# A change to a kernel

A Trainium2 kernel in Tile. Each change is traced through the code before it is run; then its result is given, and at the end why.

## The inputs

From the reference program:

~~~python
D_MODEL = 1024
BATCH = 1
SEQ = 1024
DEPTH = 1
N_META = 16
CHUNK = 64
META_PAD = (-N_META) % CHUNK
DN_HEADS = 8
DN_DK = 128
DN_DV = 128
DN_QK = DN_HEADS * DN_DK
DN_VW = DN_HEADS * DN_DV
DN_CONV = 5
SC_WIDTH = 1024
SC_CONV = 3
D_FF = -(-8 * D_MODEL // (3 * 256)) * 256
RMS_EPS = 1e-6
L2_EPS = 1e-6
SPLIT_SIZES = [DN_QK, DN_QK, DN_VW, DN_VW, 2 * DN_HEADS, 2 * DN_HEADS,
               SC_WIDTH, SC_WIDTH, SC_WIDTH, D_MODEL, D_MODEL]
W_IN_COLS = sum(SPLIT_SIZES)
SPLIT_POINTS = list(np.cumsum(SPLIT_SIZES)[:-1].tolist())
kernel_name = "hybrid_deltanet_shortconv_encoder"
_drawn_inputs = setup_inputs
def setup_inputs(seed: int = 0) -> dict:
    key = jax.random.key(seed)
    ks = jax.random.split(key, 20)
    f32 = jnp.float32
    def nrm(k, shape, scale):
        return jax.random.normal(k, shape, f32) * scale
    x = jax.random.normal(ks[0], (BATCH, SEQ, D_MODEL), f32)
    meta_tokens = nrm(ks[1], (N_META, D_MODEL), 1.0)
    norm1_w = 1.0 + nrm(ks[2], (DEPTH, D_MODEL), 0.02)
    w_in = nrm(ks[3], (DEPTH, D_MODEL, W_IN_COLS), D_MODEL ** -0.5)
    dn_conv_w = nrm(ks[4], (DEPTH, DN_CONV, DN_QK * 2 + DN_VW), DN_CONV ** -0.5)
    A_log = jnp.log(jax.random.uniform(ks[5], (DEPTH, 2, DN_HEADS), f32, 1.0, 16.0))
    dt = jnp.exp(jax.random.uniform(ks[6], (DEPTH, 2, DN_HEADS), f32, np.log(1e-3), np.log(1e-1)))
    dt_bias = dt + jnp.log(-jnp.expm1(-dt))
    dn_norm_w = 1.0 + nrm(ks[7], (DEPTH, DN_DV), 0.02)
    sc_conv_w = nrm(ks[8], (DEPTH, SC_CONV, SC_WIDTH), SC_CONV ** -0.5)
    w_branch_dn = nrm(ks[9], (DEPTH, DN_VW, D_MODEL), DN_VW ** -0.5)
    w_branch_sc = nrm(ks[10], (DEPTH, SC_WIDTH, D_MODEL), SC_WIDTH ** -0.5)
    w_out = nrm(ks[11], (DEPTH, D_MODEL, D_MODEL), D_MODEL ** -0.5)
    norm2_w = 1.0 + nrm(ks[12], (DEPTH, D_MODEL), 0.02)
    w_gate_up = nrm(ks[13], (DEPTH, D_MODEL, 2 * D_FF), D_MODEL ** -0.5)
    w_down = nrm(ks[14], (DEPTH, D_FF, D_MODEL), D_FF ** -0.5)
    final_norm_w = 1.0 + nrm(ks[15], (D_MODEL,), 0.02)
    return {"x": x, "meta_tokens": meta_tokens, "norm1_w": norm1_w, "w_in": w_in,
            "dn_conv_w": dn_conv_w, "A_log": A_log, "dt_bias": dt_bias, "dn_norm_w": dn_norm_w,
            "sc_conv_w": sc_conv_w, "w_branch_dn": w_branch_dn, "w_branch_sc": w_branch_sc,
            "w_out": w_out, "norm2_w": norm2_w, "w_gate_up": w_gate_up, "w_down": w_down,
            "final_norm_w": final_norm_w}
def setup_inputs(seed=0):
    import zlib
    import numpy as np
    out = dict(_drawn_inputs(seed))
    spreads = {}
    factors = {'meta_tokens': 3.73,
     'norm1_w': 2.724,
     'dn_norm_w': 29.639,
     'norm2_w': 13.373,
     'final_norm_w': 8.189}
    for name, (base, spread) in spreads.items():
        noise = np.random.default_rng([zlib.crc32(name.encode()), seed]).standard_normal(out[name].shape)
        drawn = base * np.exp(spread * noise) if base else spread * noise
        out[name] = __import__('jax').numpy.asarray(drawn.astype(out[name].dtype))
    for name, factor in factors.items():
        out[name] = (out[name] * factor).astype(out[name].dtype)
    return out
~~~

## The kernel

This version passes the check below. Parts that the changes do not touch are left out, as marked.

~~~python
from contextlib import ExitStack
import concourse.bass as bass
import concourse.tile as tile
from concourse import mybir
from concourse.masks import make_identity
from concourse._compat import with_exitstack
F32 = mybir.dt.float32
F32R = mybir.dt.float32r
I32 = mybir.dt.int32
AF = mybir.ActivationFunctionType
ALU = mybir.AluOpType
PSUM = bass.MemoryType.PSUM
MARKS = {}
def mk(label, r):
    MARKS[r.ins.name] = label
DRAM = bass.MemoryType.DRAM
P = 128
D = 1024
KT = 8
SEQ = 1024
META = 16
L = SEQ + META
H = 8
NC = 8
FF = 2816
NF = FF // P
EPS = 1e-6
NEG = -1e30
OQ, OK, OV, OZ, OBA, OSB, OSC, OSX, OGA, OGB = (
    0, 1024, 2048, 3072, 4096, 4128, 5152, 6176, 7200, 8224)
@with_exitstack
def encoder_layer(ctx: ExitStack, tc: tile.TileContext, x, meta, norm1_w, w_in,
# ... lines 33 to 36 left out
    w_in, w_bdn, w_bsc, w_out, w_gu, w_down = (
        w_in[0], w_bdn[0], w_bsc[0], w_out[0], w_gu[0], w_down[0])
    def tap(name, src):
        if dbg and name in dbg:
            nc.sync.dma_start(dbg[name], src)
    keep = ctx.enter_context(tc.tile_pool(name="keep", bufs=1))
    wp = ctx.enter_context(tc.tile_pool(name="wp", bufs=2))
    s4p = ctx.enter_context(tc.tile_pool(name="s4p", bufs=4))
    ap_ = ctx.enter_context(tc.tile_pool(name="ap", bufs=1))
    ps = ctx.enter_context(tc.tile_pool(name="ps", bufs=3, space=PSUM))
    dr = ctx.enter_context(tc.tile_pool(name="dr", bufs=1, space=DRAM))
    cnt = {"n": 0}
    def uid(s):
        cnt["n"] += 1
        return f"{s}_{cnt['n']}"
    def s4(n=1040):
        return s4p.tile([P, 1044], F32, tag="s4", name=uid("s4"))[:, :n]
    def psm():
        return ps.tile([P, 512], F32, tag="m", name=uid("pm"), bufs=3)
    def psd():
        return ps.tile([P, 512], F32, tag="d", name=uid("pd"), bufs=5)
    rot = {"i": 0}
    def psany():
        rot["i"] += 1
        return psm() if rot["i"] % 8 < 3 else psd()
    ident = keep.tile([P, P], F32, name="ident")
    make_identity(nc, ident)
    mm = nc.tensor.matmul
    def split(hi, lo, src):
        nc.scalar.copy(hi, src)
        nc.vector.tensor_tensor(out=lo, in0=src, in1=hi.bitcast(F32), op=ALU.subtract)
    def wload(src, c0, n=P):
        raw = wp.tile([P, KT, P], F32, tag="raw", name=uid("raw"))
        wh = wp.tile([P, KT, P], F32R, tag="wh", name=uid("wh"))
        wl = wp.tile([P, KT, P], F32R, tag="wl", name=uid("wl"))
        nc.sync.dma_start(raw[:, :, :n], src[:, c0:c0 + n].rearrange("(k p) c -> p k c", p=P))
        split(wh[:, :, :n], wl[:, :, :n], raw[:, :, :n])
        return wh, wl
    def wrows(src, r0):
        raw = wp.tile([P, KT * P], F32, tag="raw", name=uid("raw"))
        wh = wp.tile([P, KT * P], F32R, tag="wh", name=uid("wh"))
        wl = wp.tile([P, KT * P], F32R, tag="wl", name=uid("wl"))
        nc.sync.dma_start(raw, src[r0:r0 + P, :])
        split(wh, wl, raw)
        return wh, wl
    def dense(po, w, xx, t0, n, m=P):
        wh, wl = w
        xh, xl = xx
        for k in range(KT):
            mm(po[:m, :n], wh[:, k, :m], xh[:, k, t0:t0 + n], start=(k == 0), stop=False)
            mm(po[:m, :n], wh[:, k, :m], xl[:, k, t0:t0 + n], start=False, stop=False)
            mm(po[:m, :n], wl[:, k, :m], xh[:, k, t0:t0 + n], start=False, stop=(k == KT - 1))
    def rsqrt(y, a, tmp):
        nc.vector.tensor_scalar(out=y.bitcast(I32), in0=a.bitcast(I32), scalar1=1, scalar2=None,
                                op0=ALU.logical_shift_right)
        nc.vector.tensor_scalar(out=y.bitcast(I32), in0=y.bitcast(I32), scalar1=-1,
                                scalar2=0x5F3759DF, op0=ALU.mult, op1=ALU.add)
        for _ in range(3):
            nc.vector.tensor_tensor(out=tmp, in0=y, in1=y, op=ALU.mult)
            nc.vector.scalar_tensor_tensor(out=tmp, in0=tmp, scalar=-0.5, in1=a,
                                           op0=ALU.mult, op1=ALU.mult)
            nc.vector.scalar_tensor_tensor(out=y, in0=tmp, scalar=1.5, in1=y,
                                           op0=ALU.add, op1=ALU.mult)
    def rms_scale(pool, src, p, tag):
        junk = s4(D)
        ss = pool.tile([P, 3], F32, tag=tag, name=uid(tag), bufs=3)
        nc.scalar.activation(junk[:p], src, AF.Square, accum_out=ss[:p, 0:1])
        nc.vector.tensor_scalar(out=ss[:p, 0:1], in0=ss[:p, 0:1], scalar1=1.0 / D, scalar2=EPS,
                                op0=ALU.mult, op1=ALU.add)
        rsqrt(ss[:p, 1:2], ss[:p, 0:1], ss[:p, 2:3])
        return ss[:p, 1:2]
    def norm_T(src, p, rs, wrow, xx, t0):
        hn = s4(D)
        nc.vector.scalar_tensor_tensor(out=hn[:p], in0=src, scalar=rs, in1=wrow[:p],
                                       op0=ALU.mult, op1=ALU.mult)
        xh, xl = xx
        for g in range(2):
            pt = psany().rearrange("p (k t) -> p k t", k=4)
            for k in range(4):
                kk = 4 * g + k
                nc.tensor.transpose(pt[:, k, :p], hn[:p, kk * P:(kk + 1) * P], ident[:p, :p])
            split(xh[:, 4 * g:4 * g + 4, t0:t0 + p], xl[:, 4 * g:4 * g + 4, t0:t0 + p], pt[:, :, :p])
    p_d = [dr.tile([P, SEQ], F32, name=f"p_d{i}") for i in range(KT)]
    ta_d = [dr.tile([P, SEQ], F32, name=f"ta_d{i}") for i in range(KT)]
    tb_d = [dr.tile([P, SEQ], F32, name=f"tb_d{i}") for i in range(KT)]
    o_d = [dr.tile([P, SEQ], F32, name=f"o_d{i}") for i in range(KT)]
    xn_d = [dr.tile([P, D], F32, name=f"xn_d{i}") for i in range(KT)]
    cols = keep.tile([P, 25], F32, name="cols")
    hx = (ap_.tile([P, KT, L], F32R, tag="ah", name="hTh"),
          ap_.tile([P, KT, L], F32R, tag="al", name="hTl"))
    ph1 = ctx.enter_context(ExitStack())
    c1 = ph1.enter_context(tc.tile_pool(name="c1", bufs=1))
    with tc.tile_pool(name="st", bufs=1) as st:
        w1row = st.tile([P, D], F32, name="w1row")
        nc.sync.dma_start(w1row, norm1_w[0:1, :].broadcast_to([P, D]))
        for t in range(9):
            p = P if t < 8 else META
            xr = s4(D)
            if t == 0:
                nc.sync.dma_start(xr[:META], meta)
                nc.sync.dma_start(xr[META:P], x[0:P - META])
            else:
                nc.sync.dma_start(xr[:p], x[P * t - META:P * t - META + p])
            rs = rms_scale(st, xr[:p], p, "ss")
            norm_T(xr[:p], p, rs, w1row, hx, P * t)
        rows = st.tile([P, 2, P], F32, name="rows")
        nc.sync.dma_start(rows[:120, 0], dn_conv_w[0].rearrange("k (t p) -> (k t) p", p=P))
        nc.sync.dma_start(rows[:24, 1], sc_conv_w[0].rearrange("k (t p) -> (k t) p", p=P))
        nc.sync.dma_start(rows[24:25, 1], dn_norm_w)
        wc = c1.tile([P, 5, 24], F32, name="wc")
        pt = psd()
        nc.tensor.transpose(pt[:, :120], rows[:120, 0], ident[:120, :120])
        nc.scalar.mul(wc.rearrange("p k t -> p (k t)"), pt[:, :120], 0.5)
        pt = psd()
        nc.tensor.transpose(pt[:, :25], rows[:25, 1], ident[:25, :25])
        nc.scalar.copy(cols[:, :24], pt[:, :24])
        nc.scalar.mul(cols[:, 24:25], pt[:, 24:25], 0.5)
        def tri(name, diag, up, pool):
            m = pool.tile([P, P], F32, name=name)
            nc.gpsimd.memset(m, 1.0)
            s = 1 if up else -1
            nc.gpsimd.affine_select(out=m, in_=m, compare_op=ALU.is_ge if diag else ALU.is_gt,
                                    fill=0.0, base=0, pattern=[[s, P]], channel_multiplier=-s)
            return m
        U = [tri("Uf", True, True, st), tri("Ub", True, False, st)]
        E_ = [tri("Ef", False, False, st), tri("Eb", False, True, st)]
        ones = st.tile([P, P], F32, name="ones")
        nc.gpsimd.memset(ones, 1.0)
        U2 = [st.tile([P, P], F32, name="U2f"), st.tile([P, P], F32, name="U2b")]
# ... lines 166 to 172 left out
        for d in range(2):
            m = c1.tile([P, P], F32, name=f"mask{d}")
# ... lines 175 to 178 left out
        for t0, n in ((0, 348), (348, 346), (694, 346)):
# ... lines 180 to 182 left out
        BA = st.tile([P, 9, 32], F32, name="BA")
        nc.vector.memset(BA, 0.0)
        pt = psd()
# ... lines 186 to 188 left out
        pt = psd()
        nc.tensor.transpose(pt[:META, :32], bas[:32, 0:META], ident[:32, :32])
        nc.vector.tensor_copy(BA[:META, 8, :], pt[:META, :32])
        beta = c1.tile([P, 9, 16], F32, name="beta")
        nc.scalar.activation(beta, BA[:, :, 0:16], AF.Tanh, scale=0.5)
        nc.vector.tensor_scalar(out=beta, in0=beta, scalar1=0.5, scalar2=0.5, op0=ALU.mult, op1=ALU.add)
        dtb = st.tile([P, 16], F32, name="dtb")
        alg = st.tile([P, 16], F32, name="alg")
# ... lines 197 to 200 left out
        a_ = st.tile([P, 9, 16], F32, name="a_")
        nc.vector.tensor_tensor(out=a_, in0=BA[:, :, 16:32], in1=dtb.unsqueeze(1).broadcast_to([P, 9, 16]), op=ALU.add)
        e_ = st.tile([P, 9, 16], F32, name="e_")
# ... lines 204 to 206 left out
        z_ = st.tile([P, 9, 16], F32, name="z_")
# ... lines 208 to 210 left out
        z2 = st.tile([P, 9, 16], F32, name="z2")
        nc.vector.tensor_tensor(out=z2, in0=z_, in1=z_, op=ALU.mult)
        sr = st.tile([P, 9, 16], F32, name="sr")
# ... lines 214 to 218 left out
        g = st.tile([P, 9, 16], F32, name="g")
# ... lines 220 to 225 left out
        negG2 = c1.tile([P, 9, 16], F32, name="negG2")
        negEG = c1.tile([P, 9, 16], F32, name="negEG")
        ed = c1.tile([P, 9, 16], F32, name="ed")
        eGl = c1.tile([P, 9, 16], F32, name="eGl")
        grow = dr.tile([2, 9, 8, P], F32, name="grow")
        erow = dr.tile([2, 8, 8, P], F32, name="erow")
        for d in range(2):
# ... lines 233 to 242 left out
            gc = st.tile([P, 9, 8], F32, name=f"gc{d}")
            nc.vector.tensor_copy(gc, gd)
            gcf = gc.rearrange("p c h -> p (c h)")
            pr = psd()
            mm(pr[:72, 0:P], gcf, U2[d], start=True, stop=True)
            mm(pr[:64, P:2 * P], gcf[:, :64], U[d], start=True, stop=True)
            rr = st.tile([P, 2, P], F32, name=f"rr{d}")
# ... lines 250 to 252 left out
            nc.sync.dma_start(erow[d].rearrange("c h i -> (c h) i"), rr[:64, 1])
        nc.vector.tensor_scalar(out=negEG, in0=negEG, scalar1=-1.0, scalar2=None, op0=ALU.mult)
        Dm = c1.tile([META, 8, META], F32, name="Dm")
        nc.sync.dma_start(Dm, grow[0:1, 8, :, 0:META].broadcast_to([META, 8, META]))
        nc.vector.tensor_tensor(out=Dm, in0=Dm, in1=mask[0][:META, :META].unsqueeze(1).broadcast_to([META, 8, META]), op=ALU.add)
        for h in range(H):
            nc.scalar.activation(Dm[:, h], Dm[:, h], AF.Exp, bias=negG2[:META, 8, h:h + 1])
    dn = ph1.enter_context(tc.tile_pool(name="dn", bufs=1))
    def conv_silu(raw, col, dst):
        acc = dn.tile([P, 1044], F32, tag="sb", name=uid("acc"), bufs=3)[:, :L]
        nc.vector.tensor_scalar(out=acc, in0=raw[:, 0:L], scalar1=wc[:, 0, col:col + 1], scalar2=None, op0=ALU.mult)
        for t in range(1, 5):
            nc.vector.scalar_tensor_tensor(out=acc, in0=raw[:, t:t + L], scalar=wc[:, t, col:col + 1], in1=acc,
                                           op0=ALU.mult, op1=ALU.add)
        th = s4(L)
        nc.scalar.activation(th, acc, AF.Tanh)
        mk(f'silu{col}',nc.vector.scalar_tensor_tensor(out=dst, in0=th, scalar=1.0, in1=acc, op0=ALU.add, op1=ALU.mult))
    def proj_qkv(h):
        kq = dn.tile([P, 2, L], F32, tag="kq", name=uid("kq"), bufs=2)
        vT = dn.tile([P, 1044], F32, tag="sb", name=uid("vT"), bufs=3)[:, :L]
        for off, col, dst in ((OK, 8 + h, kq[:, 0]), (OQ, h, kq[:, 1]), (OV, 16 + h, vT)):
            w = wload(w_in, off + h * P)
            lab=f'h{h} proj{off//1024}'
            raw = s4(1044)
            nc.gpsimd.memset(raw[:, 0:2], 0.0)
            nc.gpsimd.memset(raw[:, L + 2:L + 4], 0.0)
            for t0, n in ((0, 348), (348, 346), (694, 346)):
                po = psm()
                dense(po, w, hx, t0, n)
                mk(lab,nc.scalar.copy(raw[:, 2 + t0:2 + t0 + n], po[:, :n]))
            conv_silu(raw, col, dst)
        return kq, vT
    FS = nc.gpsimd
    def delta(h, kq, vT):
        kT, qT = kq[:, 0], kq[:, 1]
        def cs(c):
            return slice(META + c * P, META + (c + 1) * P)
        small = dn.tile([P, 9, 12], F32, tag="small", name=uid("small"), bufs=1)
        ssk, ssq, rk2, ssk1, y, tmp, sk = (small[:, :, i] for i in range(7))
        cc, ce = small[:, :, 7:9], small[:, :, 9:11]
        sso = small[:, :, 11]
        nc.vector.memset(small, 1.0)
        kn = dn.tile([P, 9, P], F32, tag="kn", name=uid("kn"))
        for c2 in range(4):
            pt = psd().rearrange("p (c a d) -> p c a d", c=2, a=2)
            for c in range(2):
                for a, s in ((0, kT), (1, qT)):
                    mk(f'h{h} prepT', nc.tensor.transpose(pt[:, c, a], s[:, cs(2 * c2 + c)], ident))
            nc.scalar.copy(kn[:, 2 * c2:2 * c2 + 2], pt[:, :, 0])
            for c in range(2):
                for a, s in ((0, ssk), (1, ssq)):
                    jk = dn.tile([P, P], F32, tag="jk", name=uid("jk"), bufs=2)
                    nc.scalar.activation(jk, pt[:, c, a], AF.Square, accum_out=s[:, 2 * c2 + c:2 * c2 + c + 1])
        pt = psd()
        nc.tensor.transpose(pt[:META, :P], kT[:, 0:META], ident)
        nc.scalar.copy(kn[:META, 8], pt[:META, :P])
        jk = dn.tile([P, P], F32, tag="jk", name=uid("jk"), bufs=2)
        nc.scalar.activation(jk[:META], pt[:META, :P], AF.Square, accum_out=ssk[:META, 8:9])
        nc.vector.tensor_scalar(out=ssk1, in0=ssk, scalar1=EPS, scalar2=None, op0=ALU.add)
        nc.vector.reciprocal(rk2, ssk1)
        hb = beta.rearrange("p c (d h) -> p c d h", d=2)[:, :, :, h]
        he = ed.rearrange("p c (d h) -> p c d h", d=2)[:, :, :, h]
        nc.vector.tensor_tensor(out=cc, in0=hb, in1=rk2.unsqueeze(2).broadcast_to([P, 9, 2]), op=ALU.mult)
        nc.vector.tensor_tensor(out=ce, in0=cc, in1=he, op=ALU.mult)
        rsqrt(y, ssk1, tmp)
        nc.vector.tensor_tensor(out=sk, in0=y, in1=ssk1, op=ALU.mult)
        vS = dn.tile([P, 9, P], F32, tag="vS", name=uid("vS"))
        for c4 in range(2):
            pt = psd().rearrange("p (c d) -> p c d", c=4)
            for c in range(4):
                nc.tensor.transpose(pt[:, c], vT[:, cs(4 * c4 + c)], ident)
            for c in range(4):
                nc.scalar.activation(vS[:, 4 * c4 + c], pt[:, c], AF.Copy, scale=sk[:, 4 * c4 + c:4 * c4 + c + 1])
        pt = psd()
        nc.tensor.transpose(pt[:META, :P], vT[:, 0:META], ident)
        nc.scalar.activation(vS[:META, 8], pt[:META, :P], AF.Copy, scale=sk[:META, 8:9])
        NP = dn.tile([P, NC, 2, P], F32, tag="NP", name=uid("NP"))
        PQ = dn.tile([P, NC, 2, P], F32, tag="PQ", name=uid("PQ"))
        for c in range(NC):
            pk = psd()
            mk(f'h{h} KKQ{c}', mm(pk[:, :2 * P].rearrange("p (a t) -> p a t", a=2), kT[:, cs(c)], kq[:, :, cs(c)], start=True, stop=True))
            for d in range(2):
                hd = d * 8 + h
                gb = dn.tile([P, P], F32, tag="gb", name=uid("gb"), bufs=4)
                nc.sync.dma_start(gb, grow[d, c, h:h + 1, :].broadcast_to([P, P]))
                nc.gpsimd.tensor_tensor(out=gb, in0=gb, in1=mask[d], op=ALU.add)
                nc.scalar.activation(gb, gb, AF.Exp, bias=negG2[:, c, hd:hd + 1])
                nc.vector.scalar_tensor_tensor(out=NP[:, c, d], in0=pk[:, 0:P], scalar=cc[:, c, d:d + 1], in1=gb,
                                               op0=ALU.mult, op1=ALU.mult)
                nc.vector.tensor_tensor(out=PQ[:, c, d], in0=pk[:, P:2 * P], in1=gb, op=ALU.mult)
        pk = psd()
        mm(pk[:META, :META], kT[:, 0:META], kT[:, 0:META], start=True, stop=True)
        Nm = dn.tile([META, META], F32, tag="Nm", name=uid("Nm"))
        nc.vector.scalar_tensor_tensor(out=Nm, in0=pk[:META, :META], scalar=cc[:META, 8, 0:1], in1=Dm[:, h],
                                       op0=ALU.mult, op1=ALU.mult)
        nd = dr.tile([65, 32, 32], F32, tag="nd", name=uid("nd"), bufs=2)
        pd = dr.tile([65, 32, 32], F32, tag="pd", name=uid("pd"), bufs=2)
        ptd = dr.tile([65, 32, 32], F32, tag="ptd", name=uid("ptd"), bufs=2)
        fN = dn.tile([65, 32, 32], F32, tag="fN", name=uid("fN"))
        fP = dn.tile([65, 32, 32], F32, tag="fP", name=uid("fP"))
        fR = dn.tile([65, 32, 32], F32, tag="fR", name=uid("fR"))
        for d in range(2):
            for b in range(4):
                r = d * 32 + b * 8
                mk(f'h{h} nd', nc.sync.dma_start(nd[r:r + 8].rearrange("c j i -> j c i"), NP[32 * b:32 * b + 32, :, d, 32 * b:32 * b + 32]))
        nc.sync.dma_start(nd[64, 0:META, 0:META], Nm)
        nc.gpsimd.memset(fN[64:65], 0.0)
        nc.sync.dma_start(fN[0:32], nd[0:32])
        nc.sync.dma_start(fR[32:64], nd[32:64])
        nc.sync.dma_start(fN[64:65, 0:META, 0:META], nd[64:65, 0:META, 0:META])
        FS.tensor_copy(fN[32:64], fR[32:64].rearrange("p j i -> p i j"))
        mk(f'h{h} FS0', FS.tensor_scalar(out=fP, in0=fN, scalar1=-1.0, scalar2=None, op0=ALU.mult))
        FS.memset(fP.rearrange("p j i -> p (j i)")[:, 0:1024:33], 1.0)
        for j in range(1, 31):
            n = 31 - j
            tm = dn.tile([65, 256], F32, tag="tm", name=uid("tm"), bufs=2)
            tv = tm[:, :j * n].rearrange("p (r i) -> p r i", r=j)
            FS.tensor_tensor(out=tv, in0=fP[:, 0:j, j:j + 1].broadcast_to([65, j, n]),
                             in1=fN[:, j:j + 1, j + 1:32].broadcast_to([65, j, n]), op=ALU.mult)
            FS.tensor_tensor(out=fP[:, 0:j, j + 1:32], in0=fP[:, 0:j, j + 1:32], in1=tv, op=ALU.subtract)
        mk(f'h{h} FS1',FS.tensor_copy(fR, fP.rearrange("p j i -> p i j")))
        nc.sync.dma_start(pd, fP)
        nc.sync.dma_start(ptd, fR)
        def nat(t, r):
            return t[r:r + 8].rearrange("c j i -> j c i")
        X64 = dn.tile([P, NC, 64], F32, tag="X64", name=uid("X64"))
        Xe = dn.tile([P, NC, 32], F32, tag="Xe", name=uid("Xe"))
        nc.gpsimd.memset(X64[0:32, :, 32:64], 0.0)
        nc.gpsimd.memset(X64[96:128, :, 0:32], 0.0)
        B = lambda b: slice(32 * b, 32 * b + 32)
        for b in range(4):
            nc.sync.dma_start(NP[B(b), :, 0, B(b)], nat(pd, b * 8))
            nc.sync.dma_start(NP[B(b), :, 1, B(b)], nat(ptd, 32 + b * 8))
        nc.sync.dma_start(X64[B(0), :, 0:32], nat(ptd, 0))
        nc.sync.dma_start(X64[B(1), :, 32:64], nat(ptd, 8))
        nc.sync.dma_start(Xe[B(2)], nat(ptd, 16))
        nc.sync.dma_start(Xe[B(1)], nat(pd, 32 + 8))
        nc.sync.dma_start(X64[B(2), :, 0:32], nat(pd, 32 + 16))
        nc.sync.dma_start(X64[B(3), :, 32:64], nat(pd, 32 + 24))
        Pm = dn.tile([META, META], F32, tag="Pm", name=uid("Pm"))
        mk(f'h{h} Pm', nc.sync.dma_start(Pm, pd[64, 0:META, 0:META]))
        pairs = ((0, 0, 1, X64, 0), (0, 2, 3, Xe, 0), (1, 1, 0, Xe, 0), (1, 3, 2, X64, 32))
        T2 = dn.tile([P, NC, 32], F32, tag="T2", name=uid("T2"))
        pt = psd()[:, :256].rearrange("p (c i) -> p c i", c=NC)
        for d, a, b, Xs, xo in pairs:
            for c in range(NC):
                mm(pt[B(b), c], NP[B(a), c, d, B(b)], Xs[B(a), c, xo:xo + 32], start=True, stop=True)
        mk(f'h{h} T2',nc.scalar.mul(T2, pt, -1.0))
        pp = psd()[:, :256].rearrange("p (c i) -> p c i", c=NC)
        px = psd()[:, :256].rearrange("p (c i) -> p c i", c=NC)
        for d, a, b, Xs, xo in pairs:
            for c in range(NC):
                mm(pp[B(a), c], T2[B(b), c], NP[B(b), c, d, B(b)], start=True, stop=True)
                if Xs is X64:
                    mm(px[B(b), c], NP[B(b), c, d, B(b)], T2[B(b), c], start=True, stop=True)
        for i, (d, a, b, Xs, xo) in enumerate(pairs):
            if i % 2:
                nc.vector.tensor_copy(NP[B(a), :, d, B(b)], pp[B(a)])
            else:
                nc.scalar.copy(NP[B(a), :, d, B(b)], pp[B(a)])
        nc.vector.tensor_copy(X64[B(1), :, 0:32], px[B(1)])
        nc.scalar.copy(X64[B(2), :, 32:64], px[B(2)])
        lo, hi = slice(0, 64), slice(64, 128)
        T3 = dn.tile([P, NC, 64], F32, tag="T3", name=uid("T3"))
        pt = psd().rearrange("p (c i) -> p c i", c=NC)
        for c in range(NC):
            mm(pt[hi, c], NP[lo, c, 0, hi], X64[lo, c], start=True, stop=True)
            mm(pt[lo, c], NP[hi, c, 1, lo], X64[hi, c], start=True, stop=True)
        nc.scalar.mul(T3, pt, -1.0)
        pp = psd().rearrange("p (c i) -> p c i", c=NC)
        for c in range(NC):
            mm(pp[lo, c], T3[hi, c], NP[hi, c, 0, hi], start=True, stop=True)
            mm(pp[hi, c], T3[lo, c], NP[lo, c, 1, lo], start=True, stop=True)
        nc.scalar.copy(NP[lo, :, 0, hi], pp[lo])
        mk(f'h{h} lev',nc.vector.tensor_copy(NP[hi, :, 1, lo], pp[hi]))
        if h == 0:
            tap("NP", NP)
            tap("PQ", PQ)
            tap("kn", kn[:, :8])
            tap("vS", vS[:, :8])
        oacc = dn.tile([P, NC, P], F32, tag="oacc", name=uid("oacc"))
        def solve(d, c, p, S):
            hd = d * 8 + h
            r0 = vS[:p, c]
            if S is not None:
                pa = psd()[:p, :P]
                mm(pa, kT[:, cs(c)], S, start=True, stop=True)
                r0 = dn.tile([P, P], F32, tag="r0", name=uid("r0"), bufs=2)[:p]
                nc.vector.scalar_tensor_tensor(out=r0, in0=pa, scalar=negEG[:p, c, hd:hd + 1], in1=vS[:p, c],
                                               op0=ALU.mult, op1=ALU.add)
            pb = psd()[:p, :P]
            mm(pb, Pm if c == 8 else NP[:, c, d], r0, start=True, stop=True)
            w = dn.tile([P, P], F32, tag="w", name=uid("w"), bufs=2)[:p]
            nc.vector.tensor_scalar(out=w, in0=pb, scalar1=ce[:p, c, d:d + 1], scalar2=None, op0=ALU.mult)
            if c == 8:
                return None, w
            v2 = dn.tile([P, P], F32, tag="v2", name=uid("v2"), bufs=2)
            nc.scalar.activation(v2, pb, AF.Copy, scale=cc[:, c, d:d + 1])
            return v2, w
        def update(d, c, p, S, w):
            hd = d * 8 + h
            pu = psd()[:, :P]
            mk(f'h{h} upd{d}{c}',mm(pu, kn[:p, c], w, start=True, stop=True))
            Sn = dn.tile([P, P], F32, tag=f"S{d}", name=uid("S"), bufs=2)
            if S is None:
                nc.vector.tensor_copy(Sn, pu)
            else:
                nc.vector.scalar_tensor_tensor(out=Sn, in0=S, scalar=eGl[:, c, hd:hd + 1], in1=pu,
                                               op0=ALU.mult, op1=ALU.add)
            return Sn
        S = [None, None]
        _, w = solve(0, 8, META, None)
        S[0] = update(0, 8, META, None, w)
        seen = set()
        for i in range(NC):
            for d in range(2):
                c = i if d == 0 else NC - 1 - i
                v2, w = solve(d, c, P, S[d])
                po = psd()[:, :P]
                if S[d] is not None:
                    eb = dn.tile([P, P], F32, tag="eb", name=uid("eb"), bufs=4)
                    nc.sync.dma_start(eb, erow[d, c, h:h + 1, :].broadcast_to([P, P]))
                    nc.gpsimd.tensor_tensor(out=eb, in0=eb, in1=qT[:, cs(c)], op=ALU.mult)
                    mm(po, eb, S[d], start=True, stop=False)
                mm(po, PQ[:, c, d], v2, start=S[d] is None, stop=True)
                if c in seen:
                    nc.vector.tensor_tensor(out=oacc[:, c], in0=po, in1=oacc[:, c], op=ALU.add)
                    jk = dn.tile([P, P], F32, tag="jk", name=uid("jk"), bufs=2)
                    nc.scalar.activation(jk, oacc[:, c], AF.Square, accum_out=sso[:, c:c + 1])
                else:
                    seen.add(c)
                    nc.scalar.copy(oacc[:, c], po)
                if i < NC - 1:
                    S[d] = update(d, c, P, S[d], w)
        if h == 0:
            tap("oacc", oacc)
        nc.vector.tensor_scalar(out=ssq, in0=ssq, scalar1=EPS, scalar2=EPS * P, op0=ALU.add, op1=ALU.mult)
        nc.vector.scalar_tensor_tensor(out=sso, in0=sso, scalar=1.0 / P, in1=ssq, op0=ALU.mult, op1=ALU.add)
        rsqrt(y, sso, tmp)
        for c4 in range(2):
            oT = dn.tile([P, 512], F32, tag="oT", name=uid("oT"))
            pt = psd().rearrange("p (c t) -> p c t", c=4)
            for c in range(4):
                cc_ = 4 * c4 + c
                nc.vector.tensor_scalar(out=oacc[:, cc_], in0=oacc[:, cc_], scalar1=y[:, cc_:cc_ + 1], scalar2=None,
                                        op0=ALU.mult)
                nc.tensor.transpose(pt[:, c], oacc[:, cc_], ident)
            nc.scalar.copy(oT.rearrange("p (c t) -> p c t", c=4), pt)
            mk(f'h{h} oT',nc.sync.dma_start(o_d[h][:, c4 * 512:(c4 + 1) * 512], oT))
    def short_conv(j):
        w = wload(w_in, OSC + j * P)
        cx = s4(1028)
        chunks = [(14 + 342 * i, 342) for i in range(3)]
        for t0, n in chunks:
# ... lines 507 to 511 left out
        for t0, n in chunks:
# ... lines 513 to 527 left out
        mk(f'sc{j}',nc.sync.dma_start(p_d[j], yc))
    def gate(off, j, dst):
        w = wload(w_in, off + j * P)
        th = s4(SEQ)
        for i in range(2):
            po = psm()
            dense(po, w, hx, META + 512 * i, 512)
            nc.scalar.activation(th[:, 512 * i:512 * i + 512], po, AF.Tanh, scale=0.5)
        mk(f'gate{off}-{j}',nc.sync.dma_start(dst, th))
# ... lines 537 to 541 left out
        kq, vT = proj_qkv(h)
# ... lines 543 to 548 left out
    bp = ph2.enter_context(tc.tile_pool(name="bp", bufs=1))
    ox = (bp.tile([P, KT, SEQ], F32R, tag="bh", name="oh"), bp.tile([P, KT, SEQ], F32R, tag="bl", name="ol"))
    mg = bp.tile([P, KT, SEQ], F32, tag="mg", name="mg")
# ... lines 552 to 575 left out
    px_ = (ap_.tile([P, KT, L], F32R, tag="ah", name="pxh"), ap_.tile([P, KT, L], F32R, tag="al", name="pxl"))
# ... lines 577 to 591 left out
    woh = bp.tile([P, KT, D], F32R, tag="bh", name="woh")
    wol = bp.tile([P, KT, D], F32R, tag="bl", name="wol")
    for k in range(KT):
        raw = wp.tile([P, D], F32, tag="raw", name=uid("raw"))
        nc.sync.dma_start(raw, w_out[k * P:(k + 1) * P, :])
        split(woh[:, k], wol[:, k], raw)
    wrow = bp.tile([P, D], F32, name="w2row")
    nc.sync.dma_start(wrow, norm2_w[0:1, :].broadcast_to([P, D]))
    h2 = (ap_.tile([P, KT, L], F32R, tag="ah", name="h2h"), ap_.tile([P, KT, L], F32R, tag="al", name="h2l"))
    for t in range(KT):
        mh = wp.tile([P, KT, P], F32R, tag="wh", name=uid("mh"))
        ml = wp.tile([P, KT, P], F32R, tag="wl", name=uid("ml"))
        split(mh, ml, mg[:, :, t * P:(t + 1) * P])
        xr = s4(D)
# ... lines 606 to 615 left out
        rs = rms_scale(keep, xr, P, "ss2")
        norm_T(xr, P, rs, wrow, h2, t * P)
    ph2.close()
    fp = ctx.enter_context(tc.tile_pool(name="fp", bufs=1))
    act = fp.tile([P, NF, SEQ], F32, name="act")
    for j in range(NF):
        wg = wload(w_gu, j * P)
        wu = wload(w_gu, FF + j * P)
        for i in range(2):
            pg, pu = psany(), psany()
            sl = slice(512 * i, 512 * i + 512)
            dense(pg, wg, h2, 512 * i, 512)
            sg = fp.tile([P, 512], F32, tag="sg", name=uid("sg"), bufs=2)
            nc.scalar.activation(sg, pg, AF.Silu)
            dense(pu, wu, h2, 512 * i, 512)
            nc.vector.tensor_tensor(out=act[:, j, sl], in0=pu, in1=sg, op=ALU.mult)
    wfr = fp.tile([P, D], F32, name="wfr")
    nc.sync.dma_start(wfr, final_w.unsqueeze(0).broadcast_to([P, D]))
    ring = (ap_.tile([P, 4, 512], F32R, tag="ah", name="acth"), ap_.tile([P, 4, 512], F32R, tag="al", name="actl"))
    for half in range(2):
        acc = [[psm() if 2 * t + n < 3 else psd() for n in range(2)] for t in range(4)]
        for k in range(NF):
            wh, wl = wrows(w_down, k * P)
            ah, al = ring[0][:, k % 4], ring[1][:, k % 4]
            split(ah, al, act[:, k, half * 512:half * 512 + 512])
            for t in range(4):
                ts_ = slice(t * P, (t + 1) * P)
                for n in range(2):
                    sl = slice(512 * n, 512 * n + 512)
                    mm(acc[t][n], ah[:, ts_], wh[:, sl], start=(k == 0), stop=False)
                    mm(acc[t][n], ah[:, ts_], wl[:, sl], start=False, stop=False)
                    mm(acc[t][n], al[:, ts_], wh[:, sl], start=False, stop=(k == NF - 1))
        for t in range(4):
            tt = half * 4 + t
            xr = s4(D)
            nc.sync.dma_start(xr, xn_d[tt])
            for n in range(2):
                sl = slice(512 * n, 512 * n + 512)
# ... lines 654 to 657 left out
_INS = ["x", "meta_tokens", "norm1_w", "w_in", "dn_conv_w", "A_log", "dt_bias", "dn_norm_w", "sc_conv_w",
        "w_branch_dn", "w_branch_sc", "w_out", "norm2_w", "w_gate_up", "w_down", "final_norm_w"]
def kernel(**inputs):
# ... lines 661 to 666 left out
    for name in _INS:
        a = _np.ascontiguousarray(inputs[name])
        arrays[f"in_{name}_dram"] = a
        args.append(nc.dram_tensor(f"in_{name}_dram", a.shape, mybir.dt.from_np(a.dtype), kind="ExternalInput").ap())
    args.append(nc.dram_tensor("out_0_dram", (1, SEQ, D), F32, kind="ExternalOutput").ap())
# ... lines 672 to 676 left out
~~~

## The check

Each version is built for the chip and then run in the instruction-level simulator with its race detector on. The run must end, and the outputs must be finite and agree with the reference within bounds. A version can fail by a data race, a semaphore race, a deadlock, NaN or inf, wrong values, a read of memory that it has not written, or a refusal by the build. The simulator fills memory that was never written with NaN and refuses most reads of bytes that still belong to an earlier tile. Tile gives a tile its slot at its first write; tiles of one tag take their slots in the order in which the code first writes them, while other ready work may be reordered; a deadlock over slots is found when the kernel is built. The race detector takes semaphore waits and drains, with what follows from them, as order. Queue order serves between TensorE's matmuls and transposes, except in the row-tile case below; on another engine it does not order a compute instruction's write after an earlier compute instruction's read, whatever the distance. It also counts as data races, when nothing orders them, two engines on one PSUM bank and 32-partition quadrant, reads included; two matmuls from different row tiles of one tiling mode into one bank and quadrant; and two Pool instructions in which different Q7 cores both read or both write the same 16 partitions, the cores being counted from each operand's start partition. A wait on an engine's compute instruction covers its earlier compute instructions. Most reads of SBUF or PSUM bytes last written under another tensor's name are refused, padding included.

## Change 1, to the kernel above

~~~diff
--- before.py
+++ after.py
@@ -54,11 +54,13 @@
     def psm():
         return ps.tile([P, 512], F32, tag="m", name=uid("pm"), bufs=3)
     def psd():
-        return ps.tile([P, 512], F32, tag="d", name=uid("pd"), bufs=5)
+        return ps.tile([P, 512], F32, tag="e", name=uid("pe"), bufs=2)
+    def pss():
+        return ps.tile([P, 512], F32, tag="d", name=uid("pd"), bufs=3)
     rot = {"i": 0}
     def psany():
         rot["i"] += 1
-        return psm() if rot["i"] % 8 < 3 else psd()
+        return (psm, psm, psm, psd, psd, pss, pss, pss)[rot["i"] % 8]()
     ident = keep.tile([P, P], F32, name="ident")
     make_identity(nc, ident)
     mm = nc.tensor.matmul
@@ -97,16 +99,16 @@
                                            op0=ALU.mult, op1=ALU.mult)
             nc.vector.scalar_tensor_tensor(out=y, in0=tmp, scalar=1.5, in1=y,
                                            op0=ALU.add, op1=ALU.mult)
-    def rms_scale(pool, src, p, tag):
-        junk = s4(D)
+    def rms_scale(pool, src, p, tag, junk=None):
+        junk = s4(D) if junk is None else junk
         ss = pool.tile([P, 3], F32, tag=tag, name=uid(tag), bufs=3)
         nc.scalar.activation(junk[:p], src, AF.Square, accum_out=ss[:p, 0:1])
         nc.vector.tensor_scalar(out=ss[:p, 0:1], in0=ss[:p, 0:1], scalar1=1.0 / D, scalar2=EPS,
                                 op0=ALU.mult, op1=ALU.add)
         rsqrt(ss[:p, 1:2], ss[:p, 0:1], ss[:p, 2:3])
         return ss[:p, 1:2]
-    def norm_T(src, p, rs, wrow, xx, t0):
-        hn = s4(D)
+    def norm_T(src, p, rs, wrow, xx, t0, hn=None):
+        hn = s4(D) if hn is None else hn
         nc.vector.scalar_tensor_tensor(out=hn[:p], in0=src, scalar=rs, in1=wrow[:p],
                                        op0=ALU.mult, op1=ALU.mult)
         xh, xl = xx
@@ -131,14 +133,14 @@
         nc.sync.dma_start(w1row, norm1_w[0:1, :].broadcast_to([P, D]))
         for t in range(9):
             p = P if t < 8 else META
-            xr = s4(D)
+            xr = st.tile([P, D], F32, tag="xr", name=uid("xr"), bufs=4)
             if t == 0:
                 nc.sync.dma_start(xr[:META], meta)
                 nc.sync.dma_start(xr[META:P], x[0:P - META])
             else:
                 nc.sync.dma_start(xr[:p], x[P * t - META:P * t - META + p])
-            rs = rms_scale(st, xr[:p], p, "ss")
-            norm_T(xr[:p], p, rs, w1row, hx, P * t)
+            rs = rms_scale(st, xr[:p], p, "ss", st.tile([P, D], F32, tag="jk", name=uid("jk"), bufs=1))
+            norm_T(xr[:p], p, rs, w1row, hx, P * t, st.tile([P, D], F32, tag="hn", name=uid("hn"), bufs=2))
         rows = st.tile([P, 2, P], F32, name="rows")
         nc.sync.dma_start(rows[:120, 0], dn_conv_w[0].rearrange("k (t p) -> (k t) p", p=P))
         nc.sync.dma_start(rows[:24, 1], sc_conv_w[0].rearrange("k (t p) -> (k t) p", p=P))
@@ -259,7 +261,7 @@
             nc.scalar.activation(Dm[:, h], Dm[:, h], AF.Exp, bias=negG2[:META, 8, h:h + 1])
     dn = ph1.enter_context(tc.tile_pool(name="dn", bufs=1))
     def conv_silu(raw, col, dst):
-        acc = dn.tile([P, 1044], F32, tag="sb", name=uid("acc"), bufs=3)[:, :L]
+        acc = dn.tile([P, 1044], F32, tag="sb", name=uid("acc"), bufs=2)[:, :L]
         nc.vector.tensor_scalar(out=acc, in0=raw[:, 0:L], scalar1=wc[:, 0, col:col + 1], scalar2=None, op0=ALU.mult)
         for t in range(1, 5):
             nc.vector.scalar_tensor_tensor(out=acc, in0=raw[:, t:t + L], scalar=wc[:, t, col:col + 1], in1=acc,
@@ -269,7 +271,7 @@
         mk(f'silu{col}',nc.vector.scalar_tensor_tensor(out=dst, in0=th, scalar=1.0, in1=acc, op0=ALU.add, op1=ALU.mult))
     def proj_qkv(h):
         kq = dn.tile([P, 2, L], F32, tag="kq", name=uid("kq"), bufs=2)
-        vT = dn.tile([P, 1044], F32, tag="sb", name=uid("vT"), bufs=3)[:, :L]
+        vT = dn.tile([P, 1044], F32, tag="sb", name=uid("vT"), bufs=2)[:, :L]
         for off, col, dst in ((OK, 8 + h, kq[:, 0]), (OQ, h, kq[:, 1]), (OV, 16 + h, vT)):
             w = wload(w_in, off + h * P)
             lab=f'h{h} proj{off//1024}'
@@ -287,12 +289,12 @@
         kT, qT = kq[:, 0], kq[:, 1]
         def cs(c):
             return slice(META + c * P, META + (c + 1) * P)
-        small = dn.tile([P, 9, 12], F32, tag="small", name=uid("small"), bufs=1)
+        small = dn.tile([P, 9, 12], F32, tag="small", name=uid("small"), bufs=2)
         ssk, ssq, rk2, ssk1, y, tmp, sk = (small[:, :, i] for i in range(7))
         cc, ce = small[:, :, 7:9], small[:, :, 9:11]
         sso = small[:, :, 11]
         nc.vector.memset(small, 1.0)
-        kn = dn.tile([P, 9, P], F32, tag="kn", name=uid("kn"))
+        kn = dn.tile([P, 9, P], F32, tag="kn", name=uid("kn"), bufs=2)
         for c2 in range(4):
             pt = psd().rearrange("p (c a d) -> p c a d", c=2, a=2)
             for c in range(2):
@@ -316,18 +318,8 @@
         nc.vector.tensor_tensor(out=ce, in0=cc, in1=he, op=ALU.mult)
         rsqrt(y, ssk1, tmp)
         nc.vector.tensor_tensor(out=sk, in0=y, in1=ssk1, op=ALU.mult)
-        vS = dn.tile([P, 9, P], F32, tag="vS", name=uid("vS"))
-        for c4 in range(2):
-            pt = psd().rearrange("p (c d) -> p c d", c=4)
-            for c in range(4):
-                nc.tensor.transpose(pt[:, c], vT[:, cs(4 * c4 + c)], ident)
-            for c in range(4):
-                nc.scalar.activation(vS[:, 4 * c4 + c], pt[:, c], AF.Copy, scale=sk[:, 4 * c4 + c:4 * c4 + c + 1])
-        pt = psd()
-        nc.tensor.transpose(pt[:META, :P], vT[:, 0:META], ident)
-        nc.scalar.activation(vS[:META, 8], pt[:META, :P], AF.Copy, scale=sk[:META, 8:9])
-        NP = dn.tile([P, NC, 2, P], F32, tag="NP", name=uid("NP"))
-        PQ = dn.tile([P, NC, 2, P], F32, tag="PQ", name=uid("PQ"))
+        NP = dn.tile([P, NC, 2, P], F32, tag="NP", name=uid("NP"), bufs=2)
+        PQ = dn.tile([P, NC, 2, P], F32, tag="PQ", name=uid("PQ"), bufs=2)
         for c in range(NC):
             pk = psd()
             mk(f'h{h} KKQ{c}', mm(pk[:, :2 * P].rearrange("p (a t) -> p a t", a=2), kT[:, cs(c)], kq[:, :, cs(c)], start=True, stop=True))
@@ -348,9 +340,9 @@
         nd = dr.tile([65, 32, 32], F32, tag="nd", name=uid("nd"), bufs=2)
         pd = dr.tile([65, 32, 32], F32, tag="pd", name=uid("pd"), bufs=2)
         ptd = dr.tile([65, 32, 32], F32, tag="ptd", name=uid("ptd"), bufs=2)
-        fN = dn.tile([65, 32, 32], F32, tag="fN", name=uid("fN"))
+        fN = dn.tile([P, 9, P], F32, tag="vS", name=uid("fN"))[:65].rearrange("p a b -> p (a b)")[:, :1024].rearrange("p (j i) -> p j i", j=32)
         fP = dn.tile([65, 32, 32], F32, tag="fP", name=uid("fP"))
-        fR = dn.tile([65, 32, 32], F32, tag="fR", name=uid("fR"))
+        fR = dn.tile([P, 1024], F32, tag="G", name=uid("fR"))[:65].rearrange("p (j i) -> p j i", j=32)
         for d in range(2):
             for b in range(4):
                 r = d * 32 + b * 8
@@ -365,7 +357,7 @@
         FS.memset(fP.rearrange("p j i -> p (j i)")[:, 0:1024:33], 1.0)
         for j in range(1, 31):
             n = 31 - j
-            tm = dn.tile([65, 256], F32, tag="tm", name=uid("tm"), bufs=2)
+            tm = dn.tile([65, 256], F32, tag="tm", name=uid("tm"), bufs=1)
             tv = tm[:, :j * n].rearrange("p (r i) -> p r i", r=j)
             FS.tensor_tensor(out=tv, in0=fP[:, 0:j, j:j + 1].broadcast_to([65, j, n]),
                              in1=fN[:, j:j + 1, j + 1:32].broadcast_to([65, j, n]), op=ALU.mult)
@@ -375,7 +367,7 @@
         nc.sync.dma_start(ptd, fR)
         def nat(t, r):
             return t[r:r + 8].rearrange("c j i -> j c i")
-        X64 = dn.tile([P, NC, 64], F32, tag="X64", name=uid("X64"))
+        X64 = dn.tile([P, 1024], F32, tag="G", name=uid("X64"))[:, :512].rearrange("p (c i) -> p c i", c=NC)
         Xe = dn.tile([P, NC, 32], F32, tag="Xe", name=uid("Xe"))
         nc.gpsimd.memset(X64[0:32, :, 32:64], 0.0)
         nc.gpsimd.memset(X64[96:128, :, 0:32], 0.0)
@@ -391,6 +383,16 @@
         nc.sync.dma_start(X64[B(3), :, 32:64], nat(pd, 32 + 24))
         Pm = dn.tile([META, META], F32, tag="Pm", name=uid("Pm"))
         mk(f'h{h} Pm', nc.sync.dma_start(Pm, pd[64, 0:META, 0:META]))
+        vS = dn.tile([P, 9, P], F32, tag="vS", name=uid("vS"))
+        for c4 in range(2):
+            pt = psd().rearrange("p (c d) -> p c d", c=4)
+            for c in range(4):
+                nc.tensor.transpose(pt[:, c], vT[:, cs(4 * c4 + c)], ident)
+            for c in range(4):
+                nc.scalar.activation(vS[:, 4 * c4 + c], pt[:, c], AF.Copy, scale=sk[:, 4 * c4 + c:4 * c4 + c + 1])
+        pt = psd()
+        nc.tensor.transpose(pt[:META, :P], vT[:, 0:META], ident)
+        nc.scalar.activation(vS[:META, 8], pt[:META, :P], AF.Copy, scale=sk[:META, 8:9])
         pairs = ((0, 0, 1, X64, 0), (0, 2, 3, Xe, 0), (1, 1, 0, Xe, 0), (1, 3, 2, X64, 32))
         T2 = dn.tile([P, NC, 32], F32, tag="T2", name=uid("T2"))
         pt = psd()[:, :256].rearrange("p (c i) -> p c i", c=NC)
@@ -398,8 +400,8 @@
             for c in range(NC):
                 mm(pt[B(b), c], NP[B(a), c, d, B(b)], Xs[B(a), c, xo:xo + 32], start=True, stop=True)
         mk(f'h{h} T2',nc.scalar.mul(T2, pt, -1.0))
-        pp = psd()[:, :256].rearrange("p (c i) -> p c i", c=NC)
-        px = psd()[:, :256].rearrange("p (c i) -> p c i", c=NC)
+        pb2 = psd().rearrange("p (a c i) -> p a c i", a=2, c=NC)
+        pp, px = pb2[:, 0], pb2[:, 1]
         for d, a, b, Xs, xo in pairs:
             for c in range(NC):
                 mm(pp[B(a), c], T2[B(b), c], NP[B(b), c, d, B(b)], start=True, stop=True)
@@ -413,7 +415,7 @@
         nc.vector.tensor_copy(X64[B(1), :, 0:32], px[B(1)])
         nc.scalar.copy(X64[B(2), :, 32:64], px[B(2)])
         lo, hi = slice(0, 64), slice(64, 128)
-        T3 = dn.tile([P, NC, 64], F32, tag="T3", name=uid("T3"))
+        T3 = dn.tile([P, 512], F32, tag="oT", name=uid("T3")).rearrange("p (c i) -> p c i", c=NC)
         pt = psd().rearrange("p (c i) -> p c i", c=NC)
         for c in range(NC):
             mm(pt[hi, c], NP[lo, c, 0, hi], X64[lo, c], start=True, stop=True)
@@ -430,17 +432,17 @@
             tap("PQ", PQ)
             tap("kn", kn[:, :8])
             tap("vS", vS[:, :8])
-        oacc = dn.tile([P, NC, P], F32, tag="oacc", name=uid("oacc"))
-        def solve(d, c, p, S):
+        oacc = dn.tile([P, 1024], F32, tag="G", name=uid("oacc")).rearrange("p (c i) -> p c i", c=NC)
+        def solve(d, c, p, S, bank):
             hd = d * 8 + h
             r0 = vS[:p, c]
             if S is not None:
-                pa = psd()[:p, :P]
+                pa = bank[:p, 0]
                 mm(pa, kT[:, cs(c)], S, start=True, stop=True)
                 r0 = dn.tile([P, P], F32, tag="r0", name=uid("r0"), bufs=2)[:p]
                 nc.vector.scalar_tensor_tensor(out=r0, in0=pa, scalar=negEG[:p, c, hd:hd + 1], in1=vS[:p, c],
                                                op0=ALU.mult, op1=ALU.add)
-            pb = psd()[:p, :P]
+            pb = bank[:p, 1]
             mm(pb, Pm if c == 8 else NP[:, c, d], r0, start=True, stop=True)
             w = dn.tile([P, P], F32, tag="w", name=uid("w"), bufs=2)[:p]
             nc.vector.tensor_scalar(out=w, in0=pb, scalar1=ce[:p, c, d:d + 1], scalar2=None, op0=ALU.mult)
@@ -449,9 +451,9 @@
             v2 = dn.tile([P, P], F32, tag="v2", name=uid("v2"), bufs=2)
             nc.scalar.activation(v2, pb, AF.Copy, scale=cc[:, c, d:d + 1])
             return v2, w
-        def update(d, c, p, S, w):
+        def update(d, c, p, S, w, bank):
             hd = d * 8 + h
-            pu = psd()[:, :P]
+            pu = bank[:, 2]
             mk(f'h{h} upd{d}{c}',mm(pu, kn[:p, c], w, start=True, stop=True))
             Sn = dn.tile([P, P], F32, tag=f"S{d}", name=uid("S"), bufs=2)
             if S is None:
@@ -461,14 +463,16 @@
                                                op0=ALU.mult, op1=ALU.add)
             return Sn
         S = [None, None]
-        _, w = solve(0, 8, META, None)
-        S[0] = update(0, 8, META, None, w)
+        bank = pss().rearrange("p (a n) -> p a n", a=4)
+        _, w = solve(0, 8, META, None, bank)
+        S[0] = update(0, 8, META, None, w, bank)
         seen = set()
         for i in range(NC):
             for d in range(2):
                 c = i if d == 0 else NC - 1 - i
-                v2, w = solve(d, c, P, S[d])
-                po = psd()[:, :P]
+                bank = pss().rearrange("p (a n) -> p a n", a=4)
+                v2, w = solve(d, c, P, S[d], bank)
+                po = bank[:, 3]
                 if S[d] is not None:
                     eb = dn.tile([P, P], F32, tag="eb", name=uid("eb"), bufs=4)
                     nc.sync.dma_start(eb, erow[d, c, h:h + 1, :].broadcast_to([P, P]))
@@ -483,7 +487,7 @@
                     seen.add(c)
                     nc.scalar.copy(oacc[:, c], po)
                 if i < NC - 1:
-                    S[d] = update(d, c, P, S[d], w)
+                    S[d] = update(d, c, P, S[d], w, bank)
         if h == 0:
             tap("oacc", oacc)
         nc.vector.tensor_scalar(out=ssq, in0=ssq, scalar1=EPS, scalar2=EPS * P, op0=ALU.add, op1=ALU.mult)
@@ -633,7 +637,7 @@
     nc.sync.dma_start(wfr, final_w.unsqueeze(0).broadcast_to([P, D]))
     ring = (ap_.tile([P, 4, 512], F32R, tag="ah", name="acth"), ap_.tile([P, 4, 512], F32R, tag="al", name="actl"))
     for half in range(2):
-        acc = [[psm() if 2 * t + n < 3 else psd() for n in range(2)] for t in range(4)]
+        acc = [[(psm, psm, psm, psd, psd, pss, pss, pss)[2 * t + n]() for n in range(2)] for t in range(4)]
         for k in range(NF):
             wh, wl = wrows(w_down, k * P)
             ah, al = ring[0][:, k % 4], ring[1][:, k % 4]
~~~

### Trace

1. Hunks in order.
- `psd()` becomes tag "e", bufs=2; new `pss()` is tag "d", bufs=3; `psany` rotates over m, e, d.
- `rms_scale` and `norm_T` take optional `junk`, `hn`; the first loop uses `st` tags "xr" (4), "jk" (1), "hn" (2).
- `acc` and `vT`, tag "sb": bufs 3 to 2.
- `small`, `kn`, `NP`, `PQ`: bufs 2. The `vS` block moves below the `Pm` load.
- `fN` joins tag "vS"; `fR`, `X64`, `oacc` share tag "G"; `tm` bufs 1; `T3` joins tag "oT".
- `pp` and `px` become halves of one PSUM tile `pb2`.
- `solve`, `update` and `po` use four column quarters of one `pss()` bank.
- The final `acc` takes 3 m, 2 e, 3 d.

2. PSUM count: 3 + 2 + 3 = 8 banks. The final `acc` holds eight tiles live, exactly the slots of each tag. The FFN pair `pg, pu` needs at most two of one tag, and `pg` is freed by the Silu. Lines that call `psd()` before `dn` are partly left out; the printed ones consume each tile before a third is written.

3. SBUF in `dn`, bytes per partition. Added: `small` 432, `kn` 4608, `NP` 8192, `PQ` 8192, total 21424. Removed: one "sb" slot 4176, `fN` 4096, `tm` 1024, `T3` 2048; `fR` + `X64` + `oacc` (4096 + 2048 + 4096) become 4096, saving 6144; total 17488. Net growth is about 3.9 KiB.
New total for `dn`: sb 8352, kq 16640, small 864, kn 9216, jk 1024, vS 4608, NP 16384, PQ 16384, gb 2048, fP 4096, G 4096, tm 1024, Xe 1024, T2 1024, oT 2048, r0/w/v2 3072, S 2048, eb 2048, Nm/Pm 128: 96128.
Others: `hx` 2 × 33280 = 66560; `wp` 3 × 2 × 4096 = 24576; `s4p` 4 × 4176 = 16704; `keep` under 1 KiB; `c1` about 4.3 KiB from printed tiles. The sum is about 209,000 bytes against roughly 212,992 usable. It fits by under 4 KiB, with padding and unprinted tiles unknown. A space refusal is possible, not shown. `st` gains 7 × 4096 = 28672 while `dn` is not yet open, far below the `dn` figure.

4. Does "sb" with two slots deadlock? First-write order for head h: acc_k, acc_q, acc_v, then `vT` (written by `scalar_tensor_tensor(out=dst, in0=th, ..., in1=acc)`). acc_k and acc_q are freed by their own silu. `vT` needs a slot while acc_v is live: two slots suffice provided `vT` of head h-1 is released. Its last reader is the transpose into `vS` in `delta(h-1)`, which needs nothing from head h. The driver loop is partly left out; if `delta(h)` follows `proj_qkv(h)`, the chain closes. acc_k(h+1) uses the slot freed by acc_v(h).

5. Tag "vS", one slot: `fN` is first written by `memset(fN[64:65])`, last read in the j=30 trip; `vS` is then written, after `Pm`, and read until the last `solve`. `fN`(h+1) waits on that. `vS` needs `sk` and `vT`, both ready earlier. All of `fN` read is written: rows 0:32 by DMA, 32:64 by `tensor_copy`, row 64 by memset over the 1024 viewed elements. The psd tiles holding V transposes wait on the `fN` release, which needs no PSUM. No cycle.

6. Tag "G", one slot: `fR`, then `X64`, then `oacc`. `fR` is last read by `dma_start(ptd, fR)`; the `X64` memsets follow. `X64` is last read by `mm(pt[hi, c], NP[lo, c, 0, hi], X64[lo, c])`, before any `solve`. `oacc` is first written by `nc.scalar.copy(oacc[:, c], po)`. `X64` coverage: rows 0:32 by DMA (0:32) and memset (32:64); rows 32:64 by `px` copy and DMA; rows 64:96 by DMA and `px` copy; rows 96:128 by memset and DMA. Every quarter has its writer under the name `X64`. `fR`(h+1) waits for the last `oacc` transpose of head h. Tag "oT": `T3` is finished before the first `oT`. `tm` with one slot alternates write and read on Pool, ordered by tile release.

7. The `pss()` bank in `solve`. `pa`, `pb`, `pu` are single matmuls with start=True into columns 0:128, 128:256, 256:384. The Trainium skill, "PSUM — Partial Sum Buffer", states that a start clears bits, not data, over the bank in the quadrants that the matmul writes. The one open group is `mm(po, eb, S[d], start=True, stop=False)` then `mm(po, PQ[:, c, d], v2, start=False)`. Can another start land between them? `pu` depends on `w` only, but all are accesses of one tile's bank; if the scheduler issued `pb` or `pu` inside the group, on the chip the second matmul would overwrite and values would be wrong. In code order `pb`, po, po, `pu` is clean. Cross-engine pairs on one bank within a tile are serialized by Tile. For c=8: `pb` has K=16, M=16 and `pu` has K=16, both row tile 0, and `pu` waits on `w`.

8. `pb2`. Each matmul has K=32, M=32. Row tile is the operand start, B(b); the output quadrant is B(a) for `pp`, B(b) for `px`.
- pair (0,0,1): row tile 1; `pp` quadrant 0, `px` quadrant 1.
- pair (0,2,3): row tile 3; `pp` quadrant 2.
- pair (1,1,0): row tile 0; `pp` quadrant 1.
- pair (1,3,2): row tile 2; `pp` quadrant 3, `px` quadrant 2.
With two tiles, `pp` had quadrants 0, 2, 1, 3 and `px` had 1, 2, each from a single row tile. Now one bank holds both. Quadrant 1 is written by `mm(px[B(1), c], NP[B(1), c, 0, B(1)], T2[B(1), c])` from row tile 1 and by `mm(pp[B(1), c], T2[B(0), c], NP[B(0), c, 1, B(0)])` from row tile 0. Quadrant 2 is written from row tile 3 (`pp[B(2)]`) and row tile 2 (`px[B(2)]`).

9. Does anything order those pairs? All wait on `T2`, written once by `nc.scalar.mul(T2, pt, -1.0)` before the loop. No other engine touches `pb2` until the copies after the loop, so no semaphore chain passes from `px[B(1), 7]` to `pp[B(1), 0]`. The columns are disjoint (256:512 against 0:256), which does not help: the Trainium skill, "PSUM — Partial Sum Buffer", states that different row tiles may not write one bank at once, and measured a collision for this case. Only queue order links them, and the check does not accept it across row tiles. The conflict arises in head 0 on every schedule.

10. Ranking. The space margin of step 3 and the deadlock condition of step 4 would stop the build earlier but rest on unprinted lines. The group hazard of step 7 would come later. The row-tile conflict in `pb2` is certain once `delta(0)` runs, so the expected failure is a data race on that bank, quadrants 1 and 2.

Verdict before the run: it fails with a data race (chance of passing: 9 in 100).

### Result

The version failed with a data race.

~~~text
PsumBankConflict: PSUM bank conflict (core 0): PE WRITE(pe_196_1344) and the earlier PE WRITE(pe_196_1344) both use PSUM bank 3, partitions 32-63, and nothing orders them: the earlier instruction is PE instruction #846 and engine PE is only synchronized with PE instructions through #827. PSUM collision: two Tensor Engine matmuls from different row tiles (stationary operands at SBUF partitions 32 and 0, tiling mode 32x32) write the same PSUM bank quadrant (partitions 32-63 and 32-63) without ordering. The PE array runs different row tiles of one tiling mode concurrently; on trn2 this is NRT error 1004 (PSUM_COLLISION) at 4 or more fp32 columns per matmul and silently wrong sums at 1-2 columns.
Prior Instruction I-1360 :  PE Matmult out=[dt.float32@pe_196_1344_set+16864:[[512, 32], [1, 32]]] in=[dt.float32@T2_194_1309_set+8416:[[256, 32], [1, 32]], dt.float32@NP_123_1034_set+67360:[[2048, 32], [1, 32]]] start_tensor_calc=True stop_tensor_calc=True tile_size=(32, 32) tile_position=(32, 32) 
Current Instruction I-1369 :  PE Matmult wait:S[DMAHW1_49]>=160 out=[dt.float32@pe_196_1344_set+16384:[[512, 32], [1, 32]]] in=[dt.float32@NP_123_1034_set+128:[[2048, 32], [1, 32]], dt.float32@T2_194_1309_set:[[256, 32], [1, 32]]] start_tensor_calc=True stop_tensor_calc=True tile_size=(32, 32) tile_position=(0, 32) 
~~~

## Trying a fix

Steps 8 and 9 found this fault. Instruction I-1360 is the `px` write at offset 16864 from row tile 32; I-1369 is the `pp` write at 16384 from row tile 0. Both use bank 3, partitions 32-63. `pp` and `px` need separate banks.

~~~diff
--- before.py
+++ after.py
@@ -401,6 +401,6 @@
                 mm(pt[B(b), c], NP[B(a), c, d, B(b)], Xs[B(a), c, xo:xo + 32], start=True, stop=True)
         mk(f'h{h} T2',nc.scalar.mul(T2, pt, -1.0))
-        pb2 = psd().rearrange("p (a c i) -> p a c i", a=2, c=NC)
-        pp, px = pb2[:, 0], pb2[:, 1]
+        pp = psd()[:, :256].rearrange("p (c i) -> p c i", c=NC)
+        px = psd()[:, :256].rearrange("p (c i) -> p c i", c=NC)
         for d, a, b, Xs, xo in pairs:
             for c in range(NC):
~~~

Each quadrant of `pp` and of `px` then receives one row tile only. The pair takes both slots of tag "e"; the earlier `pt` is freed by the `T2` read, and the next `pt` waits for a copy out of the pair, so no slot cycle appears. SBUF is unchanged. The remaining risk lies after head 0's `T2`, chiefly the shared `pss()` bank and the Pool work on `eb`; it looks small. Chance of passing: 84 in 100.

The patched version passed the check.

The pass confirms the cause. The patch cures the fault: the pair again holds two banks, at the price of the shared `pb2` bank and the second slot of tag "e". "need separate banks" is too strong: order between the row tiles would also serve. "waits for a copy out of the pair" is false: a slot is freed after all copies of its tile, four for `pp`, two for `px`. The patched version was not run on a chip.

## Why change 1 failed

The deciding rule comes from the message and agrees with the Trainium skill, "PSUM — Partial Sum Buffer": different row tiles of one tiling mode must not write one bank and quadrant unordered, and queue order does not count. Before the change, two live `psd()` tiles gave two banks, each with one row tile per quadrant. A chip would be exposed too (not run): these matmuls write 32 fp32 columns, and the message gives error 1004 from 4 columns up.

The trace in hindsight. Steps 8 and 9 decided it and hold.

Step 3, "`c1` about 4.3 KiB", is false: the printed tiles give 480 + 1024 + 576 + 2304 + 512 = 4896 bytes, 4.8 KiB; the margin stays under 4 KiB. The "about 3.9 KiB" of net growth in step 3 is slightly off: 21424 - 17488 = 3936 bytes, 3.8 KiB. Step 6, "`X64` is last read by `mm(pt[hi, c], NP[lo, c, 0, hi], X64[lo, c])`", is false: the last read is the next line, `mm(pt[lo, c], NP[hi, c, 1, lo], X64[hi, c])`, which also stands before any `solve`. Step 7, "`pu` depends on `w` only", is false: it also reads `kn[:p, c]`.

Steps 2, 3 and 4 rested on left-out lines. The build accepted the kernel, which settles the space and slot-deadlock doubts. The patched version keeps the shared `pss()` bank of step 7, so that hazard did not arise in the simulator.

To carry over. When PSUM tiles written by row-tiled matmuls are merged into one bank, list for each output quadrant the operand start partitions of the matmuls that write it; two row tiles of one tiling mode on one quadrant conflict, even at disjoint columns, unless something beyond queue order orders them.
